# A change to a kernel

A Trainium2 kernel in Tile. Each change is traced through the code before it is run; then its result is given, and at the end why.

## The inputs

From the reference program:

~~~python
D_MODEL = 1024
BATCH = 1
SEQ = 512
DEPTH = 1
MEM_LEN = 256
MIX_WIDTH = D_MODEL
GDN_HEADS = 4
GDN_HEAD_DIM = 128
GDN_WIDTH = GDN_HEADS * GDN_HEAD_DIM
CFM_WIDTH = MIX_WIDTH - GDN_WIDTH
GDN_SHORT_CONV = 4
CHUNK = 64
CFM_KERNEL = 31
XATTN_HEADS = 4
XATTN_HEAD_DIM = D_MODEL // XATTN_HEADS
D_FF = 2816
FFN_CONV = 3
EPS = 1e-6
IN_COLS = 4 * GDN_WIDTH + 2 * GDN_HEADS + 2 * CFM_WIDTH
DEPTH_2 = 2
N_A_LAYERS = DEPTH_2 // 2
N_B_LAYERS = DEPTH_2 - N_A_LAYERS
RET_HEADS = 4
RET_QK_DIM = 256
RET_V_DIM = 512
RET_WIDTH = RET_HEADS * RET_V_DIM
RET_QK_WIDTH = RET_HEADS * RET_QK_DIM
RET_CHUNK = 128
ROPE_BASE = 10000.0
SB_HEADS = 8
SB_QK_DIM = 128
SB_V_DIM = 256
SB_QK_WIDTH = SB_HEADS * SB_QK_DIM
SB_WIDTH = SB_HEADS * SB_V_DIM
SB_BLOCK = 128
_drawn_inputs = setup_inputs
def setup_inputs(seed=0):
    out = dict(first_inputs(seed))
    for name, value in second_inputs(seed + 1).items():
        if name != "x":
            out[name + "_2"] = value
    return out
def setup_inputs(seed=0):
    import zlib
    import numpy as np
    out = dict(_drawn_inputs(seed))
    spreads = {}
    factors = {'cfm_ln_b': 3.114,
     'ffn_conv_b': 2.749,
     'ret_norm_post_2': 5.823,
     'kv_norm_2': 6.609,
     'sb_norm_pre_2': 6.175,
     'sb_norm_post_2': 6.991}
    for name, (base, spread) in spreads.items():
        noise = np.random.default_rng([zlib.crc32(name.encode()), seed]).standard_normal(out[name].shape)
        drawn = base * np.exp(spread * noise) if base else spread * noise
        out[name] = __import__('jax').numpy.asarray(drawn.astype(out[name].dtype))
    for name, factor in factors.items():
        out[name] = (out[name] * factor).astype(out[name].dtype)
    return out
~~~

## The kernel

This version passes the check below. Parts that the changes do not touch are left out, as marked.

~~~python
import math
from collections import deque
from contextlib import ExitStack
import numpy as np
import concourse.bass as bass
import concourse.tile as tile
from concourse import mybir
F32 = mybir.dt.float32
F32R = mybir.dt.float32r
I32 = mybir.dt.int32
AF = mybir.ActivationFunctionType
ALU = mybir.AluOpType
PSUM = bass.MemoryType.PSUM
P = 128
T = 512
NTB = 4
D = 1024
NKB = 8
EPS = 1e-6
MEM = 256
GH = 4
FF = 2816
NFF = FF // P
RSQRT_MAGIC_NEG = 1597463007 - 2147483648
_COLS = {}
# ... lines 26 to 31 left out
NCOL = _ncol
_KCOLS = {}
# ... lines 34 to 38 left out
NKC = _nk
# ... lines 40 to 42 left out
    def put(n, a):
        k[:, _KCOLS[n][0]:_KCOLS[n][1]] = a
# ... lines 45 to 67 left out
def lay_a(w, starts):
    K = w.shape[0]
    return np.ascontiguousarray(np.stack(
        [w[:, s:s + P].reshape(K // P, P, P).transpose(1, 0, 2).reshape(P, K) for s in starts]))
def lay_b(w, order):
    return np.ascontiguousarray(np.stack(
        [w[kg * 256:kg * 256 + 256, c:c + 512].reshape(2, P, 512).transpose(1, 0, 2).reshape(P, 1024)
         for kg, c in order]))
def lay_all(inp):
    f = {n: np.asarray(a) for n, a in inp.items()}
    col = lambda v: v.reshape(-1, P).T
    w_in = f["w_in"][0]
    o = {}
# ... lines 81 to 106 left out
    o["r_vg"] = lay_b(rw, [(k, b + h * 512) for h in range(4) for b in (2048, 4096) for k in range(4)])
    o["r_out"] = lay_b(f["ret_w_out_2"][0], [(2 * h + k, c) for h in range(4) for k in range(2) for c in (0, 512)])
    kv, sw = f["w_kv_2"], f["sb_w_in_2"][0]
    qk = []
# ... lines 111 to 114 left out
    o["s_v"] = lay_b(kv, [(k, 1024 + p * 512) for p in range(4) for k in range(4)])
    o["s_out"] = lay_b(f["sb_w_out_2"][0], [(2 * p + k, c) for p in range(4) for k in range(2) for c in (0, 512)])
    cols = {
        "convw": f["gdn_conv_w"][0].reshape(4, 12, P).transpose(2, 1, 0).reshape(P, 48),
        "gnorm": col(f["gdn_norm_g"][0]),
        "cfmw": f["cfm_dw_w"][0].reshape(31, 4, P).transpose(2, 1, 0).reshape(P, 124),
        "cfmb": col(f["cfm_dw_b"][0]), "lng": col(f["cfm_ln_g"][0]), "lnb": col(f["cfm_ln_b"][0]),
        "fcw": f["ffn_conv_w"][0].reshape(3, 44, P).transpose(2, 1, 0).reshape(P, 132),
        "fcb": col(f["ffn_conv_b"][0]), "kvn": col(f["kv_norm_2"]), "sbn": col(f["sb_norm_pre_2"][0]),
        "g0": col(f["norm_g"][0, 0]), "g2": col(f["norm_g"][0, 2]), "g4": col(f["norm_g"][0, 4]),
        "memg": col(f["mem_norm_g"][0]), "retg": col(f["ret_norm_pre_2"][0]),
        "alog": np.broadcast_to(f["gdn_a_log"][0], (P, 4)), "dtb": np.broadcast_to(f["gdn_dt_bias"][0], (P, 4)),
    }
# ... lines 128 to 130 left out
class Fill:
    def __init__(self):
        self.q = deque()
        self.cost = None
    def add(self, g):
        self.q.append(g)
    def take(self, us):
        while us > 0 and self.q:
            if self.cost is None:
                self.cost = next(self.q[0])
            us -= self.cost
            self.cost = next(self.q[0], None)
            if self.cost is None:
                self.q.popleft()
    def drain(self):
        self.take(1e9)
def run(g):
    for _ in g:
        pass
def block_kernel(ctx, tc, i, out, upto=5):
    nc = tc.nc
    PE, ACT, DVE, GP = nc.tensor, nc.scalar, nc.vector, nc.gpsimd
    ctx.enter_context(tc.manual_schedule(engines={mybir.EngineType.PE, mybir.EngineType.Activation, mybir.EngineType.DVE}))
    const = ctx.enter_context(tc.tile_pool(name="const", bufs=1))
    wp = ctx.enter_context(tc.tile_pool(name="w", bufs=1))
    xp = ctx.enter_context(tc.tile_pool(name="x", bufs=1))
    up = ctx.enter_context(tc.tile_pool(name="u", bufs=1))
    sp = ctx.enter_context(tc.tile_pool(name="s", bufs=1))
    pp = ctx.enter_context(tc.tile_pool(name="ps", bufs=1, space=PSUM))
    NU, NW, NRAW, FI = 44, 6, 3, 1
    NC = {1: 40, 2: 16, 4: 16, 6: 4, 8: 8, 16: 4}
    def U(shape=(P, 512), dt=F32, name="u"):
        return up.tile(list(shape), dt, tag="u", bufs=NU, name=name)
    def UR(name, n=512):
        return U((P, n), F32R, name + "h"), U((P, n), F32R, name + "l")
    def H4(name):
        return up.tile([P, D], F32, tag="h", bufs=4, name=name)
    def ACC(name="acc"):
        return pp.tile([P, 512], F32, tag="acc", bufs=5, name=name)
    def AUX(name="aux", shape=(P, 512)):
        return pp.tile(list(shape), F32, tag="aux", bufs=3, name=name)
    def col(shape, name="c"):
        return sp.tile(list(shape), F32, tag="c%d" % int(np.prod(shape[1:])), bufs=NC[int(np.prod(shape[1:]))], name=name)
    cols = const.tile([P, NCOL], F32, name="cols")
    kc = const.tile([P, NKC], F32, name="kc")
    eps = const.tile([P, 1], F32, name="eps")
    GP.memset(eps, EPS)
    def load_h(engs):
        h = [H4("h%d" % tb) for tb in range(NTB)]
        for tb in range(NTB):
            engs[tb].dma_start(h[tb], i["x"][tb * P:(tb + 1) * P, :])
        return h
    def C(n, k=None):
        a, b = _COLS[n]
        return cols[:, a:b] if k is None else cols[:, a + k:a + k + 1]
    def K(n, a0=0, a1=None):
        a, b = _KCOLS[n]
        return kc[:, a + a0:(b if a1 is None else a + a1)]
    ident = K("ident")
    V = {}
    def f32(ap):
        return ap.bitcast(F32) if ap.dtype != F32 else ap
    class Two:
        def __init__(self, tiles, n):
            self.n, self.t = n, [a.rearrange("p (k c) -> p k c", k=n) for a in tiles]
        def __getitem__(self, d):
            return self.t[d[1] // self.n][d[0], d[1] % self.n, d[2]]
    class Stream:
        def __init__(self):
            self.todo, self.raw, self.ready = deque(), deque(), deque()
        def add(self, srcs, view, scale=None):
            for s in srcs:
                self.todo.append((s, view, scale))
        def load(self, n=NRAW):
            while self.todo and len(self.raw) < n:
                src, view, scale = self.todo.popleft()
                raw = wp.tile([P, 1024], F32, tag="raw", bufs=NRAW, name="raw")
                nc.sync.dma_start(raw, src)
                self.raw.append((raw, view, scale))
        def prep(self, n, spare=False):
            while len(self.ready) < n and (self.raw or self.todo):
                self.load(1)
                raw, view, scale = self.raw.popleft()
                if spare:
                    hi, lo = ([U(dt=F32R, name="wspare") for _ in range(2)] for _ in range(2))
                else:
                    hi = wp.tile([P, 1024], F32R, tag="whi", bufs=NW, name="whi")
                    lo = wp.tile([P, 1024], F32R, tag="wlo", bufs=NW, name="wlo")
                at = lambda a, q: a[q.start // 512][:, q.start % 512:(q.stop - 1) % 512 + 1] if spare else a[:, q]
                w = 1024 // len(scale) if scale else 512 if spare else 1024
                for k in range(1024 // w):
                    q = slice(k * w, (k + 1) * w)
                    if scale is None:
                        ACT.copy(at(hi, q), raw[:, q])
                        DVE.tensor_tensor(at(lo, q), raw[:, q], f32(at(hi, q)), op=ALU.subtract)
                    else:
                        ACT.activation(at(hi, q), raw[:, q], AF.Copy, scale=scale[k])
                        DVE.scalar_tensor_tensor(at(lo, q), raw[:, q], scale[k], f32(at(hi, q)), op0=ALU.mult, op1=ALU.subtract)
                if spare:
                    self.ready.append((Two(hi, 4), Two(lo, 4)))
                else:
                    c = P if view == "a" else 512
                    self.ready.append((hi.rearrange("p (k c) -> p k c", c=c), lo.rearrange("p (k c) -> p k c", c=c)))
                self.load()
        def __call__(self, ahead=2):
            self.prep(1)
            w = self.ready.popleft()
            self.prep(ahead)
            return w
    W = Stream()
    def split(src, hi, lo):
        ACT.copy(hi, src)
        DVE.tensor_tensor(lo, src, f32(hi), op=ALU.subtract)
    def mm3(ps, a, b, start, stop):
        PE.matmul(ps, a[0], b[0], start=start, stop=False)
        PE.matmul(ps, a[0], b[1], start=False, stop=False)
        PE.matmul(ps, a[1], b[0], start=False, stop=stop)
    def kx(t, k):
        return t[0][:, k, :], t[1][:, k, :]
    def cut(t, a, b):
        return t[0][:, a:b], t[1][:, a:b]
    def dense_a(ps, w, x, cs=slice(None)):
        for k in range(NKB):
            if k % 2 == 0:
                yield 1.3
            mm3(ps[:, cs], kx(w, k), (x[0][:, k, cs], x[1][:, k, cs]), k == 0, k == NKB - 1)
    def tokens_b(ps, nk, lhs, kgs=None, ahead=2):
        for kg in (range(nk // 2) if kgs is None else kgs):
            w = W(ahead)
            for tb in range(len(ps)):
                yield 1.3
                for k in range(2):
                    kk = 2 * kg + k
                    mm3(ps[tb], lhs(kk, tb), kx(w, k), kk == 0, kk == nk - 1)
    def xl(x):
        return lambda k, tb: (x[0][:, k, tb * P:(tb + 1) * P], x[1][:, k, tb * P:(tb + 1) * P])
    def rsqrt(x, n, a, b, name="rs", x1=None):
        v, hx, y, q = (col([P, n], name + "_" + c) for c in "vhyq")
        if x1 is not None:
            DVE.tensor_tensor(q, x, x1, op=ALU.add)
            x = q
# ... lines 272 to 278 left out
        for _ in range(3):
# ... lines 280 to 286 left out
    def rsqrt_act(s, a, name):
        y, m, q, r = (col([P, 1], name + "_" + c) for c in "ymqr")
        ACT.activation(y, s, AF.Abs_reciprocal_sqrt, scale=a, bias=eps)
        DVE.tensor_scalar(m, s, -0.5 * a, -0.5 * EPS, op0=ALU.mult, op1=ALU.add)
        DVE.tensor_scalar(q, y, y, m, op0=ALU.mult, op1=ALU.mult)
        DVE.scalar_tensor_tensor(r, q, 1.5, y, op0=ALU.add, op1=ALU.mult)
        return r
    def halves(ap):
        return [ap[:, 0:512], ap[:, 512:1024]]
# ... lines 296 to 300 left out
                    PE.transpose(pt[:, q, t * P:(t + 1) * P],
                                 hs2[t][(kb + q) // 4][:, ((kb + q) % 4) * P:((kb + q) % 4 + 1) * P], ident)
            if gcol is None:
                d = (slice(None), slice(kb, kb + 2), slice(c0, c0 + 256))
                split(pt, x[0][d], x[1][d])
            else:
                for q in range(2):
                    d = (slice(None), kb + q, slice(c0, c0 + 256))
                    ACT.activation(x[0][d], pt[:, q, :], AF.Copy, scale=C(gcol, kb + q))
                for q in range(2):
                    d = (slice(None), kb + q, slice(c0, c0 + 256))
                    DVE.scalar_tensor_tensor(x[1][d], pt[:, q, :], C(gcol, kb + q), f32(x[0][d]),
                                             op0=ALU.mult, op1=ALU.subtract)
            yield
    def new_x(name, n=T):
        return (xp.tile([P, NKB, n], F32R, tag="xhi", name=name + "hi"),
                xp.tile([P, NKB, n], F32R, tag="xlo", name=name + "lo"))
    def gload(ap, name):
        g = [U(name=name + "a"), U(name=name + "b")]
        for k in range(2):
            nc.sync.dma_start(g[k], ap[k * 512:(k + 1) * 512].partition_broadcast(P))
        return g
    class Boundary:
        def __init__(self, g, gcol, name, last):
            self.g, self.gcol, self.name, self.last = g, gcol, name, last
            self.hs, self.steps, self.parts, self.sums = {}, {}, {}, {}
            self.x = None
        def pre(self, tb, k, y):
            yg = U(name="yg")
            s = col([P, 1], self.name + "ys")
            ACT.activation(U(name="junk"), y, AF.Square, accum_out=s)
            DVE.tensor_tensor(yg, y, self.g[k], op=ALU.mult)
            self.parts[tb, k] = yg, s
        def rms(self, s):
            t = col([P, 1], self.name + "t")
            DVE.tensor_tensor(t, s[0], s[1], op=ALU.add)
            return rsqrt_act(t, 1.0 / D, self.name)
        def add(self, tb):
            yg, s = zip(*(self.parts.pop((tb, k)) for k in range(2)))
            r = self.rms(s)
            for k, hh in enumerate(halves(V["h"][tb])):
                DVE.scalar_tensor_tensor(hh, yg[k], r, hh, op0=ALU.mult, op1=ALU.add)
                if self.last:
                    nc.sync.dma_start(out[tb * P:(tb + 1) * P, k * 512:(k + 1) * 512], hh)
        def squares(self, tb):
            self.sums[tb] = [col([P, 1], self.name + "s") for _ in range(2)]
            for k, hh in enumerate(halves(V["h"][tb])):
                ACT.activation(U(name="junk"), hh, AF.Square, accum_out=self.sums[tb][k])
        def norm(self, tb):
            self.scaled(tb, self.rms(self.sums.pop(tb)), tb < 3)
        def rows(self, products):
            for tb, g in enumerate(products):
                next(g)
                if tb == 3 and not self.last:
                    self.turn(0)
                next(g, None)
                if tb == 3 and not self.last:
                    self.squares(2)
                self.add(tb)
                if not self.last:
                    if tb != 2:
                        self.squares(tb)
                    if tb == 3:
                        self.norm(2)
                    if tb != 2:
                        self.norm(tb)
        def scaled(self, tb, r, dve=False):
            h = halves(V["h"][tb])
            self.hs[tb] = hs = [U(name=self.name + "_hs") for _ in range(2)]
            if dve:
                DVE.tensor_scalar(hs[0], h[0], r, None, op0=ALU.mult)
            else:
                ACT.activation(hs[0], h[0], AF.Copy, scale=r)
            DVE.tensor_scalar(hs[1], h[1], r, None, op0=ALU.mult)
        def turn(self, hf, n=4):
            if self.x is None:
                self.x = new_x(self.name)
            if hf not in self.steps:
                self.steps[hf] = turn_pair([self.hs.pop(2 * hf), self.hs.pop(2 * hf + 1)], self.x, hf * 256,
                                           self.gcol, self.name)
            for _ in range(n):
                next(self.steps[hf], None)
    def first_blocks(bd):
        bd.turn(0)
        ws, ps = [], []
        for q in range(4):
            ws.append(W(1))
            ps.append(ACC("first"))
            run(dense_a(ps[q], ws[q], bd.x, slice(0, 256)))
            if q == 2:
                bd.turn(1, 3)
        bd.turn(1)
        W.prep(2)
        for q in range(4):
            run(dense_a(ps[q], ws[q], bd.x, slice(256, 512)))
            yield ps[q]
    def begin_half(lhs, nk, name):
        ps = [ACC(name + "y0") for _ in range(NTB)]
        return ps, tokens_b(ps, nk, lhs, ahead=3)
    def out_half_then_tok(lhs, nk, bd, name, ys=None, first=None):
        ps, g = first if first is not None else begin_half(lhs, nk, name)
        run(g)
        W.prep(3)
        y0 = []
        for tb in range(NTB):
            if ys is None:
                y0.append(U(name=name + "ys"))
                ACT.copy(y0[tb], ps[tb])
            else:
                y0.append(ys[0][tb])
                DVE.tensor_tensor(y0[tb], y0[tb], ps[tb], op=ALU.add)
        W.prep(nk // 2)
        ws = [W(0) for q in range(nk // 2)]
        ACT.activation(col([P, 1], "warm"), eps, AF.Abs_reciprocal_sqrt)
        for tb in range(NTB):
            bd.pre(tb, 0, y0[tb])
        if not bd.last:
            W.prep(NW - nk // 2)
            W.prep(3, True)
        def product(tb):
            p1 = ACC(name + "y1")
            for kk in range(nk):
                mm3(p1, lhs(kk, tb), kx(ws[kk // 2], kk % 2), kk == 0, kk == nk - 1)
                if kk == nk // 2 - 1:
                    yield
            if ys is not None:
                DVE.tensor_tensor(ys[1][tb], ys[1][tb], p1, op=ALU.add)
                p1 = ys[1][tb]
            bd.pre(tb, 1, p1)
        bd.rows(product(tb) for tb in range(NTB))
    def stage1():
        h = [H4("h%d" % tb) for tb in range(NTB)]
        V["h"] = h
        def load_row(tb):
            nc.sync.dma_start(h[tb], i["x"][tb * P:(tb + 1) * P, :])
        ACT.activation(col([P, 1], "warm"), eps, AF.Abs_reciprocal_sqrt)
        load_row(0)
        load_row(1)
        nc.scalar.dma_start(kc[:, 0:P], i["kc"][:, 0:P])
        nc.scalar.dma_start(cols, i["cols"])
        W.load(1)
        load_row(2)
        W.load(2)
        load_row(3)
        W.load(3)
        wab = U((P, 64), F32, "wab")
        nc.sync.dma_start(wab, i["w_ab"])
        nc.sync.dma_start(kc[:, P:], i["kc"][:, P:])
        bd = Boundary(None, "g0", "x1", False)
        def first_norm(tb):
            s = [col([P, 1], "x1s") for _ in range(2)]
            for k, hh in enumerate(halves(h[tb])):
                ACT.activation(U(name="junk"), hh, AF.Square, accum_out=s[k])
            bd.scaled(tb, bd.rms(s), tb == 1)
        first_norm(0)
        first_norm(1)
        W.prep(1)
        bd.turn(0)
        W.prep(3)
        first_norm(2)
        first_norm(3)
        wab2 = U((P, 128), F32R, "wab2")
        wv = wab2.rearrange("p (k two c) -> p k two c", two=2, c=8)
        split(wab.rearrange("p (k c) -> p k c", c=8), wv[:, :, 0, :], wv[:, :, 1, :])
        cf, ca = [None] * 4, [None] * 4
        tapq = deque()
        def taps(n):
            for _ in range(min(n, len(tapq))):
                b, d = tapq.popleft()
                DVE.scalar_tensor_tensor(ca[b][:, d:], cf[b][:, :T - d], C("cfmw", b * 31 + 30 - d), ca[b][:, d:],
                                         op0=ALU.mult, op1=ALU.add)
        def glu(b, pa, pb):
            sg = U(name="cfs")
            ACT.activation(sg, pb, AF.Sigmoid)
            c = U(name="cfc")
            DVE.tensor_tensor(c, pa, sg, op=ALU.mult)
            a = U(name="cfacc")
            ACT.activation(a, c, AF.Identity, scale=C("cfmw", b * 31 + 30), bias=C("cfmb", b))
            cf[b], ca[b] = c, a
            if b % 2:
                tapq.extend((b - q, d) for d in range(1, 31) for q in (1, 0))
        pss = []
        for n, ps in enumerate(first_blocks(bd)):
            pss.append(ps)
            if n % 2:
                glu(n // 2, *pss[-2:])
        x = bd.x
        def cfm_blk(b):
            pa, pb = ACC("cfa"), ACC("cfb")
            yield from dense_a(pa, W(), x)
            yield from dense_a(pb, W(), x)
            glu(b, pa, pb)
        sab = U(name="sab")
        def logits():
            pab = AUX("pab")
            for k in range(NKB):
                for e in range(2):
                    PE.matmul(pab[0:16, :], wab2[:, k * 16:(k + 1) * 16], x[e][:, k, :], start=(k + e == 0),
                              stop=(k + e == NKB))
            ACT.copy(sab[0:16, :], pab[0:16, :])
        gd = const.tile([P, 18, 16], F32, name="gd")
# ... lines 502 to 504 left out
        def decay1():
# ... lines 506 to 516 left out
            ACT.activation(T0, T0, AF.Exp)
            ea = col([P, 4], "ea")
            ACT.activation(ea, C("alog"), AF.Exp)
            yield
# ... lines 521 to 531 left out
        def decay2():
            pg = AUX("pgc", (P, 32))
            PE.matmul(pg[:, 0:16], K("cum"), G, start=True, stop=True)
            PE.matmul(pg[:, 16:32], K("ones"), G, start=True, stop=True)
            DVE.tensor_copy(GC, pg[:, 0:16])
            DVE.tensor_tensor(KD, pg[:, 16:32], GC, op=ALU.subtract)
            DVE.tensor_copy(EGL, pg[:, 16:32])
        def decays(c):
            for hd in range(4):
                ACT.activation(hv(E[c])[:, hd, :], hv(E[c])[:, hd, :], AF.Exp, bias=one(LB, c, hd))
        def decay3():
            decays(2)
            decays(3)
            ACT.activation(KD, KD, AF.Exp)
            ACT.activation(BG, GC, AF.Exp)
            ACT.activation(EGL, EGL, AF.Exp)
            DVE.tensor_tensor(BG, BG, BR, op=ALU.mult)
            DVE.tensor_tensor(KD, KD, RK, op=ALU.mult)
# ... lines 550 to 552 left out
        def conv4(e, hd):
            ps = ACC("qkv")
            yield from dense_a(ps, W(), x)
            blk = e * 4 + hd
            a = U(name="qkva")
            ACT.activation(a, ps, AF.Copy, scale=C("convw", blk * 4 + 3))
            for d in range(1, 4):
                DVE.scalar_tensor_tensor(a[:, d:], ps[:, :T - d], C("convw", blk * 4 + 3 - d), a[:, d:],
                                         op0=ALU.mult, op1=ALU.add)
            raws[e][hd] = a
        def silu(e, hd):
            ACT.activation(raws[e][hd], raws[e][hd], AF.Silu)
        def hv(t):
            return t.rearrange("p (h c) -> p h c", h=4)
        def one(a, c, hd):
            return a[:, c * 4 + hd:c * 4 + hd + 1]
        def bch(a, c, n=P):
            return a[:, c * 4:c * 4 + 4].unsqueeze(2).broadcast_to((P, 4, n))
        def rows(src, c, name):
            pr = AUX(name)
            for hd in range(4):
                PE.transpose(pr[:, hd * P:(hd + 1) * P], one(src, c, hd).broadcast_to((P, P)), ident)
            return pr
        def by_rows(e, hd):
            pt = AUX("byr")
            for c in range(4):
                PE.transpose(hv(pt)[:, c, :], raws[e][hd][:, c * P:(c + 1) * P], ident)
            if e:
                kr[hd] = U(name="kr")
                ACT.copy(kr[hd], pt)
            junk = U(name="junk")
            for c in range(4):
                ACT.activation(hv(junk)[:, c, :], hv(pt)[:, c, :], AF.Square, accum_out=one(KS if e else QS, c, hd))
        gate = []
        def gate_tok():
            ws = []
            for tb in range(NTB):
                ps = ACC("gate")
                for kk in range(8):
                    if tb == 0 and kk % 2 == 0:
                        ws.append(W(1))
                    yield 0.65
                    mm3(ps, xl(x)(kk, tb), kx(ws[kk // 2], kk % 2), kk == 0, kk == 7)
                gate.append(U(name="gate"))
                ACT.activation(gate[tb], ps, AF.Silu)
        b4 = lambda a, n=4: a.unsqueeze(1).broadcast_to((P, n, a.shape[1]))
        def lengths():
            DVE.tensor_copy(RK, rsqrt(KS, 16, 1.0, EPS, "l2"))
            DVE.tensor_scalar(QE, QS, EPS * P, EPS * EPS * P, op0=ALU.mult, op1=ALU.add)
            DVE.tensor_tensor(BR, BE, RK, op=ALU.mult)
        E = [None] * 4
        def decay_rows(c):
            pr = rows(GC, c, "gcr")
            e = U(name="E")
            DVE.tensor_tensor(hv(e), hv(pr), b4(K("neg")), op=ALU.add)
            E[c] = e
        d1 = decay1()
        logits()
        for n in range(8):
            run(conv4(n % 2, n // 2))
            if n == 0:
                next(d1)
            else:
                silu((n - 1) % 2, (n - 1) // 2)
            taps(2)
            if n == 1:
                run(d1)
            elif n:
                by_rows(n % 2, n // 2 - 1)
# ... lines 622 to 626 left out
        by_rows(0, 3)
        run(conv4(2, 0))
        by_rows(1, 3)
        lengths()
        silu(2, 0)
        ACT.activation(LB, RK, AF.Ln)
        DVE.tensor_tensor(LB, LB, GC, op=ALU.subtract)
        run(conv4(2, 1))
        decays(0)
        decays(1)
        F = Fill()
# ... lines 638 to 642 left out
        M = [H4("M%d" % k) for k in range(2)]
        half = lambda t, c: t[c // 2][:, (c % 2) * 512:(c % 2) * 512 + 512]
        def cs(c):
            return slice(c * P, (c + 1) * P)
        for c in range(4):
            pk = AUX("kk")
            for hd in range(4):
                PE.matmul(hv(pk)[:, hd, :], kh[hd][:, cs(c)], kh[hd][:, cs(c)], start=True, stop=True)
            pb = rows(BR, c, "br")
            um = U(name="U")
# ... lines 653 to 655 left out
            for hd in range(4):
                PE.matmul(hv(pq)[:, hd, :], kh[hd][:, cs(c)], qh[hd][:, cs(c)], start=True, stop=True)
            at = U(name="AT")
            DVE.tensor_tensor(at, pq, E[c], op=ALU.mult)
# ... lines 660 to 680 left out
        def turn_back():
            for c in range(4):
                pm = AUX("mt")
                for hd in range(4):
                    PE.transpose(hv(pm)[:, hd, :], hv(half(Ti, c))[:, hd, :], ident)
                ACT.copy(half(M, c), pm)
# ... lines 687 to 690 left out
        for lv in range(6):
            s = 2 << lv
            even = lambda a: a.rearrange("p (b two s) -> p b two s", two=2, s=s)[:, :, 0, :]
            X = []
            for pr in range(2):
                pl = ACC("lt")
                plv = pl.rearrange("p (c h m) -> p c h m", c=2, h=4)
                for q in range(2):
                    for hd in range(4):
                        PE.matmul(plv[:, q, hd, :], hv(Um[pr * 2 + q])[:, hd, :],
                                  even(hv(half(Ti, pr * 2 + q))[:, hd, :]), start=True, stop=True)
                xx = U(name="X")
                DVE.tensor_tensor(xx.rearrange("p (h m) -> p h m", m=64), pl.rearrange("p (h m) -> p h m", m=64),
# ... lines 704 to 709 left out
            for pr in range(2):
                px = AUX("tx")
                pxv = px.rearrange("p (c h m) -> p c h m", c=2, h=4)
                for q in range(2):
                    for hd in range(4):
                        PE.matmul(pxv[:, q, hd, :], hv(half(M, pr * 2 + q))[:, hd, :], X[pr][:, q, hd, :], start=True, stop=True)
                te = Ti[pr].rearrange("p (hb two s) -> p hb two s", two=2, s=s)[:, :, 0, :]
                DVE.tensor_tensor(te, te, px.rearrange("p (hb s) -> p hb s", s=s), op=ALU.subtract)
# ... lines 718 to 722 left out
            if lv > 2:
                next(mem_norm, None)
        F.take(1)
        kd, kbg, bv, qg, wT, pvn = ({} for _ in range(6))
        def keys(c):
            if c:
                kbg[c] = U(name="kbg")
                for hd in range(4):
                    DVE.tensor_scalar(hv(kbg[c])[:, hd, :], kr[hd][:, cs(c)], one(BG, c, hd), None, op0=ALU.mult)
            if c < 3:
                kd[c] = U(name="kd")
                for hd in range(4):
                    DVE.tensor_scalar(hv(kd[c])[:, hd, :], kr[hd][:, cs(c)], one(KD, c, hd), None, op0=ALU.mult)
        def values(c):
            pv = AUX("vt")
            for hd in range(4):
                PE.transpose(hv(pv)[:, hd, :], vh[hd][:, cs(c)], ident)
            bv[c] = U(name="bv")
            for hd in range(4):
                ACT.activation(hv(bv[c])[:, hd, :], hv(pv)[:, hd, :], AF.Copy, scale=one(BE, c, hd))
        def queries(c):
            pr = rows(GC, c, "gcr")
            qg[c] = U(name="qg")
            ACT.activation(qg[c], pr, AF.Exp)
            for hd in range(4):
                DVE.tensor_tensor(hv(qg[c])[:, hd, :], hv(qg[c])[:, hd, :], qh[hd][:, cs(c)], op=ALU.mult)
        def wmat(c):
            pw = AUX("w")
            for hd in range(4):
                PE.matmul(hv(pw)[:, hd, :], hv(kbg[c])[:, hd, :], hv(half(M, c))[:, hd, :], start=True, stop=True)
            wT[c] = U(name="wT")
            ACT.activation(wT[c], pw, AF.Copy, scale=-1.0)
        def vnew(c):
            pvn[c] = ACC("vn")
            for hd in range(4):
                PE.matmul(hv(pvn[c])[:, hd, :], hv(half(M, c))[:, hd, :], hv(bv[c])[:, hd, :], start=(hd == 0),
                          stop=(c == 0 and hd == 3))
        keys(0)
        values(0)
# ... lines 762 to 769 left out
        S = None
        for c in range(4):
# ... lines 772 to 781 left out
            if c < 3:
# ... lines 783 to 787 left out
                for hd in range(4):
                    PE.matmul(hv(pS)[:, hd, :], hv(kd[c])[:, hd, :], hv(vn)[:, hd, :], start=True, stop=True)
                if c:
                    DVE.tensor_tensor(Sn, Sn, pS, op=ALU.add)
                else:
                    DVE.tensor_copy(Sn, pS)
            for hd in range(4):
                PE.matmul(hv(po)[:, hd, :], hv(AT[c])[:, hd, :], hv(vn)[:, hd, :], start=(c == 0 and hd == 0), stop=(hd == 3))
            S = Sn
            if c < 2:
# ... lines 798 to 810 left out
            if c == 2:
                xm, kT, v = tuple(Two([up.tile([P, 1024], F32R, tag="h", bufs=4, name="xm") for _ in range(2)], 4)
                                   for _ in range(2)), [], {}
                turn = turn_pair(ms, xm, 0, "memg", "xm")
                next(turn)
        F.take(1)
        next(turn)
        ron = rsqrt(SSQ, 16, 1.0 / P, QE, "on")
        F.take(1)
        next(turn)
        F.take(1)
        next(turn)
        F.add(memory_k(xm, kT))
        F.add(memory_v(xm, v))
        oT = [None] * 4
        def gated(c):
            for hd in range(4):
                o = hv(osb[c])[:, hd, :]
                DVE.scalar_tensor_tensor(o, o, one(ron, c, hd), hv(gate[c])[:, hd, :], op0=ALU.mult, op1=ALU.mult)
# ... lines 830 to 841 left out
        def cfm_finish():
            mv = col([P, 4, 2], "lnmv")
            pts = []
            for tb in range(NTB):
# ... lines 846 to 849 left out
                ACT.copy(cn, pt)
                st = col([P, 6], "lnst")
                DVE.bn_stats(st, cn)
                DVE.bn_aggr(mv[:, tb, :], st)
                pts.append(cn)
            r = rsqrt(mv[:, :, 1], 4, 1.0, EPS, "ln")
            nb = col([P, 4], "lnnb")
            DVE.scalar_tensor_tensor(nb, mv[:, :, 0], -1.0, r, op0=ALU.mult, op1=ALU.mult)
            W.prep(4)
            for tb in range(NTB):
                ACT.activation(pts[tb], pts[tb], AF.Identity, scale=r[:, tb:tb + 1], bias=nb[:, tb:tb + 1])
# ... lines 861 to 871 left out
        cT = []
        def lhs(k, tb):
            if k < 4:
                return kx(oT[tb], k)
            return cut(cT[k - 4], tb * P, (tb + 1) * P)
        first = [ACC("woy0") for _ in range(NTB)]
        F.add(tokens_b(first, 8, lhs, (0, 1), 3))
        while tapq:
            taps(1)
# ... lines 881 to 884 left out
        V["h"] = load_h([nc.sync] * 4)
        return lhs, kT, v, (first, tokens_b(first, 8, lhs, (2, 3), 3))
    def memory_rows():
        ms, s = [], col([P, 2], "mems")
        for mb in range(2):
            m = [U(name="mema"), U(name="memb")]
# ... lines 891 to 893 left out
        def norm():
            q = [col([P, 2], "memq") for _ in range(2)]
            for mb in range(2):
                for k in range(2):
                    ACT.activation(U(name="junk"), ms[mb][k], AF.Square, accum_out=q[k][:, mb:mb + 1])
            yield
            r = rsqrt(q[0], 2, 1.0 / D, EPS, "mem", x1=q[1])
            yield
            for mb in range(2):
                for k in range(2):
                    ACT.activation(ms[mb][k], ms[mb][k], AF.Copy, scale=r[:, mb:mb + 1])
            yield
        return ms, norm()
    def memory_k(x, kT):
        for b in range(0, 8, 2):
            kh, kl = UR("mk")
            ps = ACC("mk")
            for q in range(2):
                w = W()
                for us in dense_a(ps[:, q * MEM:(q + 1) * MEM], w, x):
                    yield us / 2
            split(ps, kh, kl)
            for q in range(2):
                kT.append((kh[:, q * MEM:(q + 1) * MEM], kl[:, q * MEM:(q + 1) * MEM]))
    def memory_v(x, v):
        for hf in range(2):
            ps = [ACC("mv") for _ in range(2)]
            yield from tokens_b(ps, 8, xl(x))
            for mb in range(2):
                v[mb, hf] = UR("mv")
                split(ps[mb], *v[mb, hf])
    def stage2(bd, kT, v):
        q = {}
        oT = {}
        def evac_q(b, ps):
            q[b] = UR("xq")
            split(ps, *q[b])
        def qblk(b):
            ps = ACC("xq")
            run(dense_a(ps, W(), bd.x))
            evac_q(b, ps)
        prob = {}
        def scores(hd):
            scs, nms = [], []
            for t2 in range(2):
                sc = AUX("xsc")
                scv = sc.rearrange("p (t m) -> p t m", t=2)
                for t1 in range(2):
                    tb = t2 * 2 + t1
                    for e in range(2):
                        mm3(scv[:, t1, :], cut(q[hd * 2 + e], tb * P, (tb + 1) * P), kT[hd * 2 + e], e == 0, e == 1)
                mx = col([P, 2], "mx")
                DVE.tensor_reduce(mx, scv, axis=mybir.AxisListType.X, op=ALU.max)
                nm = col([P, 2], "nm")
                DVE.tensor_scalar(nm, mx, -1.0 / 16, None, op0=ALU.mult)
                scs.append(scv)
                nms.append(nm)
            for t2 in range(2):
                sm = col([P, 2], "sm")
                p = U(name="p").rearrange("p (t m) -> p t m", t=2)
                for t1 in range(2):
# ... lines 955 to 960 left out
        pts = {}
        def turn(hd):
            pt_ = [UR("pt") for _ in range(2)]
            for mb in range(2):
                pt = AUX("xpt")
                for tb in range(NTB):
                    PE.transpose(pt[:, tb * P:(tb + 1) * P], prob[hd, tb // 2][:, tb % 2, mb * P:(mb + 1) * P], ident)
                split(pt, *pt_[mb])
            pts[hd] = pt_
        def pv(hd):
            for e in range(2):
                po = AUX("xo")
                c0 = (hd % 2) * 256 + e * P
                for mb in range(2):
                    mm3(po, cut(v[mb, hd // 2], c0, c0 + P), pts[hd][mb], mb == 0, mb == 1)
                o = UR("xo")
                split(po, *o)
                oT[hd * 2 + e] = o
        for b, ps in enumerate(first_blocks(bd)):
            evac_q(b, ps)
        lhs = lambda k, tb: cut(oT[k], tb * P, (tb + 1) * P)
        scores(0)
        qblk(4)
        turn(0)
        qblk(5)
        pv(0)
        scores(1)
        qblk(6)
        turn(1)
        qblk(7)
        pv(1)
        scores(2)
        first = begin_half(lhs, 8, "xo")
        scores(3)
        turn(2)
        F = Fill()
        F.add(first[1])
        F.take(5)
        turn(3)
        F.take(1)
        pv(2)
        F.take(4)
        pv(3)
        return lhs, first
    def stage3(bx, bd):
        parts = (12, 10)
        m = {}
        def evac(e, b, ps):
            blk = e * NFF + b
            a = U(name="upc")
            ACT.activation(a, ps, AF.Identity, scale=C("fcw", blk * 3 + 2), bias=C("fcb", blk))
            for d in range(1, 3):
                DVE.scalar_tensor_tensor(a[:, d:], ps[:, :T - d], C("fcw", blk * 3 + 2 - d), a[:, d:],
                                         op0=ALU.mult, op1=ALU.add)
            return a
        def glu(b, c0, c1):
            ACT.activation(c0, c0, AF.Silu)
            DVE.tensor_tensor(c0, c0, c1, op=ALU.mult)
            m[b] = UR("m")
            split(c0, *m[b])
        def up(b):
            cc = []
            for e in range(2):
                ps = ACC("up")
                run(dense_a(ps, W(), bx.x))
                cc.append(evac(e, b, ps))
            glu(b, *cc)
        cc = []
        for n, ps in enumerate(first_blocks(bx)):
            cc.append(evac(n % 2, n // 2, ps))
            if n % 2:
                glu(n // 2, *cc[-2:])
        n0 = parts[0]
        for b in range(2, n0 + 1):
            up(b)
        ys = []
        lhs = lambda k, tb: cut(m[k], tb * P, (tb + 1) * P)
        for hf in range(2):
            ps = [ACC("dn") for _ in range(NTB)]
            run(tokens_b(ps, n0, lhs))
            yh = [U(name="fy") for _ in range(NTB)]
            for tb in range(NTB):
                ACT.copy(yh[tb], ps[tb])
            ys.append(yh)
        for b in range(n0 + 1, NFF):
            up(b)
        lhs1 = lambda k, tb: cut(m[n0 + k], tb * P, (tb + 1) * P)
        out_half_then_tok(lhs1, parts[1], bd, "dn", ys=ys)
    def out_add(ys, lhs, name):
        W.prep(4)
        ws = [W(0) for q in range(4)]
        W.prep(2)
        for tb in range(NTB):
            for hf in range(2):
                ps = ACC(name + "y")
                for kk in range(4):
                    yield 0.65
                    mm3(ps, lhs(kk, tb), kx(ws[(kk // 2) * 2 + hf], kk % 2), kk == 0, kk == 3)
                if ys[hf][tb] is None:
                    ys[hf][tb] = U(name=name + "ys")
                    ACT.copy(ys[hf][tb], ps)
                else:
                    DVE.tensor_tensor(ys[hf][tb], ys[hf][tb], ps, op=ALU.add)
    def packed(name):
        u = [UR(name), UR(name), UR(name, 256)]
        return [cut(u[0], 0, 512), cut(u[1], 0, 384), cut(u[2], 0, 256), cut(u[1], 384, 512)]
    def stage4(bx, bd):
        cosT, sinT = U(name="cos"), U(name="sin")
        nc.sync.dma_start(cosT, i["rope"][:, 0:512])
        nc.sync.dma_start(sinT, i["rope"][:, 512:1024])
        ys = [[None] * NTB, [None] * NTB]
        qk = {}
        def rope(e, p1, p2):
            r = []
            for f1, f2, op in ((cosT, sinT, ALU.subtract), (sinT, cosT, ALU.add)):
                a, b = U(name="ra"), U(name="rb")
                DVE.tensor_tensor(a, p1, f1, op=ALU.mult)
                DVE.tensor_tensor(b, p2, f2, op=ALU.mult)
                DVE.tensor_tensor(a, a, b, op=op)
                r.append(UR("rq"))
                split(a, *r[-1])
            qk[e] = r
        def av(v, sc, on):
            mv = col([P, 4, 2], "rmv")
            for tb in range(NTB):
                po = AUX("ro")
                for j in range(tb + 1):
                    c0 = (tb - j) * P
                    mm3(po, cut(sc[j], c0, c0 + P), v[j], j == 0, j == tb)
                o = U(name="ron")
                ACT.copy(o, po)
                st = col([P, 6], "rst")
                DVE.bn_stats(st, o)
                DVE.bn_aggr(mv[:, tb, :], st)
                on.append(o)
            r = rsqrt(mv[:, :, 1], 4, 1.0, EPS, "rln")
            nb = col([P, 4], "rnb")
            DVE.scalar_tensor_tensor(nb, mv[:, :, 0], -1.0, r, op0=ALU.mult, op1=ALU.mult)
            for tb in range(NTB):
                ACT.activation(on[tb], on[tb], AF.Identity, scale=r[:, tb:tb + 1], bias=nb[:, tb:tb + 1])
        def gated(o, gps):
            sg = U(name="rsg")
            ACT.activation(sg, gps, AF.Silu)
            DVE.tensor_tensor(o, o, sg, op=ALU.mult)
        def turn(o, oT):
            pt = AUX("rot")
            for q in range(4):
                PE.transpose(pt[:, q * P:(q + 1) * P], o[:, q * P:(q + 1) * P], ident)
            t = UR("ro")
            split(pt, *t)
            oT.append([a.rearrange("p (k t) -> p k t", k=4) for a in t])
        def qk_heads(hd, between):
            for e in range(2):
                p = []
                for f in range(2):
                    p.append(ACC("rq"))
                    run(dense_a(p[f], W(), bx.x))
                    between(e * 2 + f)
                if e:
                    W.prep(4)
                rope(e, *p)
        kept = None
        for hd in range(4):
            dt = U(name="rd")
            nc.sync.dma_start(dt, i["rd"][hd])
            if hd == 0:
                p = []
                for n, ps in enumerate(first_blocks(bx)):
                    p.append(ps)
                    if n % 2:
                        rope(n // 2, *p[-2:])
            else:
                o_, oT_ = on, []
                qk_heads(hd, lambda n: [turn(o_[k], oT_) for k in ((0, 1), (2, 3), (), ())[n]])
                if hd < 3:
                    run(out_add(ys, lambda k, tb, oT_=oT_: kx(oT_[tb], k), "ro"))
                else:
                    kept = oT_
            vps = [ACC("rv") for _ in range(NTB)]
            run(tokens_b(vps, 8, xl(bx.x)))
            v = []
            for tb in range(NTB):
                v.append(UR("rv"))
                split(vps[tb], *v[tb])
            sc = packed("rs")
            for j in range(NTB):
                n = T - j * P
                ps = AUX("rsc")
                for e in range(2):
                    mm3(ps[:, :n], cut(qk[1][e], j * P, (j + 1) * P), cut(qk[0][e], j * P, T), e == 0, e == 1)
                s = U(name="rsd")
                DVE.tensor_tensor(s[:, :n], ps[:, :n], dt[:, :n], op=ALU.mult)
                split(s[:, :n], *sc[j])
            on = []
            gps = [ACC("rg") for _ in range(NTB)]
            g = tokens_b(gps, 8, xl(bx.x))
            for _ in range(5):
                next(g)
            av(v, sc, on)
            run(g)
            for tb in range(NTB):
                gated(on[tb], gps[tb])
        oT = []
        lhs = lambda k, tb: kx(kept[tb], k) if k < 4 else kx(oT[tb], k - 4)
        first = begin_half(lhs, 8, "ro")
        F = Fill()
        F.add(first[1])
        F.take(5)
        for tb in range(NTB):
            turn(on[tb], oT)
            F.take(1.3)
        out_half_then_tok(lhs, 8, bd, "ro", ys=ys, first=first)
    def stage5(bx, bd):
        sc = 128 ** -0.5
# ... lines 1175 to 1177 left out
        def evac(e, ps):
            qk[e] = UR("sq")
            split(ps, *qk[e])
        for p in range(4):
# ... lines 1182 to 1184 left out
            else:
                for e in range(4):
                    ps = ACC("sqk")
                    run(dense_a(ps, W(), bx.x))
                    evac(e, ps)
                if p < 3:
                    run(out_add(ys, lhs, "so"))
                else:
                    kept = lhs
            wr, wts, sgs, oT = {}, {}, {}, []
            def zed(hd):
                wr[hd] = []
                for tb in range(NTB):
                    L = (tb + 1) * P
                    z = AUX("z")
                    mm3(z[:, :L], cut(qk[2 + hd], tb * P, L), cut(qk[hd], 0, L), True, True)
                    n, b = U(name="sn"), U(name="sb")
                    ACT.activation(n[:, :L], z[:, :L], AF.Sigmoid, scale=-sc)
# ... lines 1203 to 1209 left out
                    wr[hd].append(b)
            def turn(hd):
                wts[hd] = packed("sw")
                for j in range(NTB):
                    pt = AUX("wt")
                    for tb in range(j, NTB):
                        PE.transpose(pt[:, (tb - j) * P:(tb - j + 1) * P], wr[hd][tb][:, j * P:(j + 1) * P], ident)
                    split(pt[:, :T - j * P], *wts[hd][j])
            def gblk(g):
                ps = ACC("sg")
                run(dense_a(ps, W(), bx.x))
                sg = U(name="ssg")
                ACT.activation(sg, ps, AF.Sigmoid)
                DVE.tensor_tensor(sg, sg, ps, op=ALU.mult)
                sgs[g] = sg
# ... lines 1225 to 1230 left out
                        PE.matmul(po[:, j * P:], a[0], w[0], start=j == 0, stop=False)
                        PE.matmul(po[:, j * P:], a[0], w[1], start=False, stop=False)
                        PE.matmul(po[:, j * P:], a[1], w[0], start=False, stop=j == 3)
                    sg = sgs[hd * 2 + e]
                    DVE.tensor_tensor(sg, sg, po, op=ALU.mult)
                    o = UR("so")
                    split(sg, *o)
                    oT.append(o)
            vps = [ACC("sv") for _ in range(NTB)]
            g = tokens_b(vps, 8, xl(bx.x))
            if p == 0:
                for _ in range(5):
                    next(g)
            zed(0)
            run(g)
            v = []
            for tb in range(NTB):
                v.append(UR("sv"))
                split(vps[tb], *v[tb])
            turn(0)
            zed(1)
            gblk(0)
            gblk(1)
            pv(0)
            turn(1)
            gblk(2)
            gblk(3)
            pv(1)
            lhs = lambda k, tb, oT=oT: cut(oT[k], tb * P, (tb + 1) * P)
        last = lambda k, tb: (kept if k < 4 else lhs)(k % 4, tb)
        out_half_then_tok(last, 8, bd, "so", ys=ys)
    kvn = [C("kvn", k) for k in range(8)]
    sbn = [C("sbn", k) for k in range(8)]
    def weight_order():
        W.add(i["w_in"][0:4], "a")
        W.add([i["w_in"][8 + 3 * hd + e] for hd in range(4) for e in range(2)], "a")
        W.add([i["w_in"][8 + 3 * hd + 2] for hd in range(4)], "a")
        W.add(i["w_in"][4:8], "a")
        W.add(i["w_gate"], "b")
        W.add(i["xa_k"], "a")
        W.add(i["xa_v"], "b")
        for q in range(8):
            W.add([i["w_out"][q]], "b", [C("gnorm", 0)] * 2 if q % 4 < 2 else None)
        W.add(i["xa_q"], "a")
        W.add(i["xa_o"], "b")
        W.add(i["f_up"][0:26], "a")
        W.add(i["f_dn"][0:12], "b")
        W.add(i["f_up"][26:44], "a")
        W.add(i["f_dn"][12:22], "b")
        for hd in range(4):
            W.add(i["r_qk"][hd * 4:hd * 4 + 4], "a")
            if hd in (1, 2):
                W.add(i["r_out"][(hd - 1) * 4:hd * 4], "b")
            W.add(i["r_vg"][hd * 8:hd * 8 + 8], "b")
        W.add([i["r_out"][8 + 2 * q + hf] for hf in range(2) for q in range(4)], "b")
        for p in range(4):
            for e in range(4):
                W.add([i["s_qk"][p * 4 + e]], "a", kvn if e < 2 else sbn)
            if p in (1, 2):
                W.add(i["s_out"][p * 4 - 4:p * 4], "b")
            for k in range(4):
                W.add([i["s_v"][p * 4 + k]], "b", kvn[2 * k:2 * k + 2])
            W.add(i["s_g"][p * 4:p * 4 + 4], "a", sbn)
        W.add([i["s_out"][8 + 2 * q + hf] for hf in range(2) for q in range(4)], "b")
    weight_order()
    lhs, kT, v, first = stage1()
    b1 = Boundary(gload(i["norm_g"][1], "gp"), "g2", "x2", upto == 1)
    out_half_then_tok(lhs, 8, b1, "wo", first=first)
    if upto < 2:
        return
    lhs, first = stage2(b1, kT, v)
    b2 = Boundary(gload(i["norm_g"][3], "gp"), "g4", "x3", upto == 2)
    out_half_then_tok(lhs, 8, b2, "xo", first=first)
    if upto < 3:
        return
    b3 = Boundary(gload(i["norm_g"][5], "gp"), "retg", "x4", upto == 3)
    stage3(b2, b3)
    if upto < 4:
        return
    b4 = Boundary(gload(i["ret_post"][0], "gp"), None, "x5", upto == 4)
    stage4(b3, b4)
    if upto < 5:
        return
    b5 = Boundary(gload(i["sb_post"][0], "gp"), None, "x6", True)
    stage5(b4, b5)
def kernel(**inputs):
    import concourse.bacc as _bacc
    from concourse.bass_utils import run_bass_kernel_spmd as _run
    nc = _bacc.Bacc("TRN2", target_bir_lowering=False, num_devices=1)
    arrays, args = {}, {}
    for name, a in lay_all(inputs).items():
        arrays[f"in_{name}_dram"] = a
        args[name] = nc.dram_tensor(f"in_{name}_dram", a.shape, mybir.dt.from_np(a.dtype), kind="ExternalInput").ap()
    out = nc.dram_tensor("out_0_dram", (T, D), F32, kind="ExternalOutput").ap()
    with tile.TileContext(nc) as tc, ExitStack() as ctx:
        block_kernel(ctx, tc, args, out)
    r = _run(nc, [arrays], core_ids=[0])
    return r.results[0]["out_0_dram"].reshape(1, T, D)
~~~

## The check

Each version is built for the chip and then run in the instruction-level simulator with its race detector on. The run must end, and the outputs must be finite and agree with the reference within bounds. A version can fail by a data race, a semaphore race, a deadlock, NaN or inf, wrong values, a read of memory that it has not written, or a refusal by the build. The simulator fills memory that was never written with NaN and refuses most reads of bytes that still belong to an earlier tile. Tile gives a tile its slot at its first write; tiles of one tag take their slots in the order in which the code first writes them, while other ready work may be reordered; a deadlock over slots is found when the kernel is built.

## Change 1, to the kernel above

~~~diff
--- before.py
+++ after.py
@@ -350,10 +350,13 @@
             self.scaled(tb, self.rms(self.sums.pop(tb)), tb < 3)
         def rows(self, products):
             for tb, g in enumerate(products):
-                next(g)
                 if tb == 3 and not self.last:
-                    self.turn(0)
-                next(g, None)
+                    for _ in range(2):
+                        next(g)
+                    for _ in range(4):
+                        self.turn(0, 1)
+                        next(g, None)
+                run(g)
                 if tb == 3 and not self.last:
                     self.squares(2)
                 self.add(tb)
@@ -400,7 +403,12 @@
     def out_half_then_tok(lhs, nk, bd, name, ys=None, first=None):
         ps, g = first if first is not None else begin_half(lhs, nk, name)
         run(g)
-        W.prep(3)
+        W.prep(nk // 2)
+        ws = [W(0) for q in range(nk // 2)]
+        if not bd.last:
+            W.prep(NW - nk // 2 - 1)
+            W.prep(2, True)
+        ACT.activation(col([P, 1], "warm"), eps, AF.Abs_reciprocal_sqrt)
         y0 = []
         for tb in range(NTB):
             if ys is None:
@@ -409,19 +417,15 @@
             else:
                 y0.append(ys[0][tb])
                 DVE.tensor_tensor(y0[tb], y0[tb], ps[tb], op=ALU.add)
-        W.prep(nk // 2)
-        ws = [W(0) for q in range(nk // 2)]
-        ACT.activation(col([P, 1], "warm"), eps, AF.Abs_reciprocal_sqrt)
         for tb in range(NTB):
             bd.pre(tb, 0, y0[tb])
         if not bd.last:
-            W.prep(NW - nk // 2)
-            W.prep(3, True)
+            W.prep(3)
         def product(tb):
             p1 = ACC(name + "y1")
             for kk in range(nk):
                 mm3(p1, lhs(kk, tb), kx(ws[kk // 2], kk % 2), kk == 0, kk == nk - 1)
-                if kk == nk // 2 - 1:
+                if kk % 2 and kk > nk - 8 and kk < nk - 1:
                     yield
             if ys is not None:
                 DVE.tensor_tensor(ys[1][tb], ys[1][tb], p1, op=ALU.add)
@@ -1055,7 +1059,7 @@
                 ps = ACC(name + "y")
                 for kk in range(4):
                     yield 0.65
-                    mm3(ps, lhs(kk, tb), kx(ws[(kk // 2) * 2 + hf], kk % 2), kk == 0, kk == 3)
+                    mm3(ps, lhs(kk, tb), kx(ws[hf * 2 + kk // 2], kk % 2), kk == 0, kk == 3)
                 if ys[hf][tb] is None:
                     ys[hf][tb] = U(name=name + "ys")
                     ACT.copy(ys[hf][tb], ps)
@@ -1117,7 +1121,7 @@
                     run(dense_a(p[f], W(), bx.x))
                     between(e * 2 + f)
                 if e:
-                    W.prep(4)
+                    W.prep(3)
                 rope(e, *p)
         kept = None
         for hd in range(4):
@@ -1280,14 +1284,14 @@
         for hd in range(4):
             W.add(i["r_qk"][hd * 4:hd * 4 + 4], "a")
             if hd in (1, 2):
-                W.add(i["r_out"][(hd - 1) * 4:hd * 4], "b")
+                W.add([i["r_out"][(hd - 1) * 4 + q] for q in (0, 2, 1, 3)], "b")
             W.add(i["r_vg"][hd * 8:hd * 8 + 8], "b")
         W.add([i["r_out"][8 + 2 * q + hf] for hf in range(2) for q in range(4)], "b")
         for p in range(4):
             for e in range(4):
                 W.add([i["s_qk"][p * 4 + e]], "a", kvn if e < 2 else sbn)
             if p in (1, 2):
-                W.add(i["s_out"][p * 4 - 4:p * 4], "b")
+                W.add([i["s_out"][p * 4 - 4 + q] for q in (0, 2, 1, 3)], "b")
             for k in range(4):
                 W.add([i["s_v"][p * 4 + k]], "b", kvn[2 * k:2 * k + 2])
             W.add(i["s_g"][p * 4:p * 4 + 4], "a", sbn)
~~~

### Trace

1. The diff, hunk by hunk.
- `rows`: the tb 3 product is interleaved with four `turn(0, 1)` steps; other products are run whole. Touches PE order, tag "acc", `turn_pair` tiles, tags "xhi"/"xlo".
- `out_half_then_tok` head: `W.prep(nk // 2)`, `ws`, `W.prep(NW - nk // 2 - 1)` and a spare `W.prep(2, True)` move ahead of the y0 evacuation. Touches "whi"/"wlo" (6 slots), "raw" (3), "u" (44).
- Tail: after `bd.pre(tb, 0, ...)`, a non-spare `W.prep(3)` replaces the spare one. The yield condition changes.
- `out_add`: index becomes `ws[hf * 2 + kk // 2]`.
- `qk_heads`: `W.prep(4)` becomes `W.prep(3)`.
- `weight_order`: `r_out` and `s_out` groups are queued in the order (0, 2, 1, 3).

2. `out_add` indices. `lay_b` order for `r_out` is k outer, c inner, so within a head entry q = 2k + hf. Queued (0, 2, 1, 3), `ws` = [(k0,c0), (k1,c0), (k0,c512), (k1,c512)]. `ws[hf * 2 + kk // 2]`: hf 0, kk 0..1 gives ws[0] = (k0,c0); hf 0, kk 2..3 gives ws[1] = (k1,c0); hf 1, kk 3 gives ws[3] = (k1,c512). Each block meets its own rows and columns. `s_out` has the same layout and permutation.

3. `W.prep(3)` in `qk_heads` prepares one block fewer. `out_add` calls `W.prep(4)` itself and `W()` calls `prep(1)`, so the order of pops is unchanged.

4. Yield count. For nk = 8: kk odd, kk > 0, kk < 7 gives kk = 1, 3, 5, three yields. For nk = 10: kk > 2, kk < 9 gives 3, 5, 7, three yields. At tb 3 two hard `next(g)` calls take two yields. The loop then runs: turn step 1, third yield; turn step 2, generator finishes with `bd.pre(3, 1, p1)`; steps 3 and 4 meet an exhausted generator with default None. No StopIteration escapes. `turn(0, 1)` pops `hs[0]` and `hs[1]` once, written by `norm(0)` and `norm(1)` at tb 0 and 1. The later `bd.turn(0)` in `first_blocks` finds the four steps taken, as before.

5. Do the "whi"/"wlo" slots suffice for nk = 8 (boundaries "wo", "xo", "ro")? `ws` takes four slots, w0..w3, held until the matmuls of `product(3)`. `W.prep(6 - 4 - 1)` = `W.prep(1)` makes A, the fifth slot. `W.prep(2, True)` makes B in four "u" tiles. `W.prep(3)` makes C, the sixth slot. Ready holds [A, B, C]; the count is 4 + 2 = 6. The slots taken belonged to first-half weights, freed by matmuls already issued in `run(g)`. In `first_blocks`, q = 0, 1 pop A and B with no new prep; q = 2 pops C and prepares D, q = 3 prepares E. By then w0..w3 are released; A, C, D, E and one more from `W.prep(2)` make five. The count fits.

6. The same count for nk = 10, the call `out_half_then_tok(lhs1, parts[1], bd, "dn", ys=ys)` with `parts[1]` = 10. Is `bd.last` true there? `b3` is built with `upto == 3` and `upto` is 5, so it is false and both `if not bd.last` blocks run.
- `W.prep(5)` and five `W(0)` pops: w0..w4, all non-spare, five slots. Ready is empty afterwards, since `prep` was never asked for more than 5 and the blocks come from `f_dn[17:22]`.
- `W.prep(6 - 5 - 1)` = `W.prep(0)`: nothing.
- `W.prep(2, True)`: two spares, eight "u" tiles. Ready length 2.
- `W.prep(3)`: one non-spare, the sixth slot.
Total 5 + 1 = 6. The suspicion of a seventh "whi" tile before the products does not hold. The old code reached the same total with one non-spare then two spares.

7. Is the spare view right for its new position? Spare tiles are `Two(hi, 4)`, view "a" with 4 k-blocks of 128 per tile. The spare is now the second ready block (nk = 8) or the first two (nk = 10). All are among the first four blocks of the next stage, `xa_q`, `f_up`, `r_qk`, `s_qk`, all view "a", read through `kx(w, k)`. With `kvn` as scale, w = 128 and `at` maps q = 640:768 to tile 1, columns 128:256. That is k-block 5.

8. After nk = 10, `first_blocks` in stage4: ready [S1, S2, C]. q = 2 pops C, prepares D; q = 3 pops D, prepares E; `W.prep(2)` prepares F. Live non-spare: C, D, E, F, four of six. D's slot comes from w0, released by product matmuls earlier in the PE order.

9. Tag "u", 44 slots, at the dn boundary. The spares are now first written before the `bd.pre(tb, 0, ...)` calls. Live at that point: `m[12..21]` 20 tiles, `ys` 8, gain `g` 2, spares 8: 38. `pre(tb, 0)` writes a junk tile, freed after its own ACT, and `yg` four times: 42, with `ys[0][tb]` released after its `yg` is written, so the live set stays near 38 to 40. The old code had the same set after its spares. Products then add `yg`, junk and `hs`, freeing `ys[1][tb]` and both `yg` per row: row 0 adds 1 + 2 and frees 1 + 2. The peak stays under 44. The transient peak moves up only during `pre`: 38 + 1 junk + 1 yg = 40 at tb 0, and level after.

10. Tag "u" at nk = 8 boundaries. The old code held four spare tiles (ready 2 to 3); the new one holds four (ready 1 to 2), written before the y0 copies. At "wo": y0 4, yg up to 4, g 2, spare 4, `kT` 8, `v` 8, `oT` and `cT` about 16, whose lines are left out. Old peak in `pre`, without spares: 34 + 4 y0 + yg and junk 2 = 40. New: 44, if `oT` and `cT` are 8 "u" tiles each. In detail: 34 + 4 spares = 38; four y0 copies give 42; at `pre(0, 0)` junk is 43, `yg` 44, then y0[0] and junk free. At tb 1..3 the level repeats. This reaches the limit and does not exceed it. The junk slot and the `yg` slot need no later instruction to free them. At "ro": `kept` 8, `oT` 8, `ys` 8, g 2, spares 4, cos/sin released: about 30. At "xo": `oT` 16, g 2, spare 4, y0 4.

11. PSUM. `ps` holds four "acc" slots until the y0 copies, which now come after the weight splits on ACT and DVE; those splits depend on no product matmul. `p1` takes the fifth slot. During the interleave `p1` stays open while `turn_pair` transposes run; its tile allocation is left out. A live tile has its own bank, and the old code also ran the turn inside the open group at tb 3. `new_x` needs the old x released; its readers precede these products.

12. Weighing. Indices, yields and weight slots close in steps 2 to 8. The riskiest new access is the spare write in `W.prep(2, True)` ahead of y0 at "wo", where the "u" count in step 10 comes to 44 of 44 on an estimate of unseen tiles; `DVE.tensor_tensor(yg, y, self.g[k], ...)` frees y0 row by row and closes it. One extra live tile would give a slot deadlock at build. The forecast is a pass.

Verdict before the run: it passes the check (chance of passing: 66 in 100).

### Result

The version passed the check.

## Why change 1 passed

A near version deadlocked:

~~~text
DeadlockException: Deadlock detected!
Tile woys_3182 (needed by I-3183, InstTensorCopy from kernel.py::415) is waiting for a slot of tag 'u' of pool 'u' (bufs=44); all of that tag's slots are held by ch_2893, ch_2916, ch_2933, ch_2958, cl_2894, cl_2917, cl_2934, cl_2959, gpa_3078, gpb_3079, mkh_2409, mkh_2517, mkh_2586, mkh_2655, mkl_2410, mkl_2518, mkl_2587, mkl_2656, mvh_2864, mvh_2868, mvh_2994, mvh_2998, mvl_2865, mvl_2869, mvl_2995, mvl_2999, oh_2435, oh_2460, oh_2487, ol_2436, ol_2461, ol_2488, wspare_3150, wspare_3151, wspare_3152, wspare_3153, wspare_3160, wspare_3161, wspare_3162, wspare_3163, wspare_3170, wspare_3171, ws [cut]
[cut]
~~~

From that version to this one:

~~~diff
--- before.py
+++ after.py
@@ -405,7 +405,8 @@
         run(g)
         W.prep(nk // 2)
+        ws = [W(0) for q in range(nk // 2)]
         if not bd.last:
-            W.prep(nk // 2 + 3, True)
-        ws = [W(0) for q in range(nk // 2)]
+            W.prep(NW - nk // 2 - 1)
+            W.prep(2, True)
         ACT.activation(col([P, 1], "warm"), eps, AF.Abs_reciprocal_sqrt)
         y0 = []
@@ -419,4 +420,6 @@
         for tb in range(NTB):
             bd.pre(tb, 0, y0[tb])
+        if not bd.last:
+            W.prep(3)
         def product(tb):
             p1 = ACC(name + "y1")
~~~

The rule comes from the code and the check: tag "u" has `NU` = 44 slots, handed out in write order. A write that finds every slot held by tiles that only work waiting behind that write frees is a build deadlock.

The tightest place is the "wo" boundary, where spare weights are now written before the `woys` copies. A spare block costs four "u" tiles. The near version's `W.prep(nk // 2 + 3, True)` made three blocks, 12 tiles. Its message lists 8 `ch`/`cl`, 2 `gp`, 8 `mk`, 8 `mv` and 6 `oh`/`ol`, which is 32. The 12 `wspare` tiles (list cut) make 44, so `woys_3182` gets no slot. The spares are last read in the next stage, the gains in `bd.pre`, and further products wait for "acc" slots that the copies free. No program was built.

Here `W.prep(NW - nk // 2 - 1)` puts one block in "whi"/"wlo", `W.prep(2, True)` makes one spare block, and the later `W.prep(3)` takes the sixth "whi" slot. The peak is 32 + 4 spares + 4 `woys` + junk + `yg` = 42. It is 44 if a fourth `oh`/`ol` pair is still held; `product(0)` had likely released that pair in the near run. Both counts fit. The pass settles nothing about the chip (not run).

The trace in hindsight. Step 10 decided it: it counted tag "u" at "wo", the place where the near version stopped. One sentence of step 12 is false: a single extra live tile would not have deadlocked, because the junk tile is freed by its own `AF.Square` activation and `yg` can then take that slot. Step 10 rested on left-out lines for `oT` and `cT`: the message confirms 8 `ch`/`cl` tiles but lists 6 `oh`/`ol`, so its base of 34 is either exact, with one pair already released, or two too high. Steps 4 and 11 rested on the left-out body of `turn_pair` for the number of steps and the PSUM tile. The pass settles that the "u" count fits at every boundary and that the interleaved turn neither deadlocks nor races in the simulator.

To carry over. When a weight prefetch into a shared tag is moved ahead of the copies that evacuate PSUM into the same tag, count the tiles of that tag live at the first copy, four per spare block here, and check that the copies and the first tiles after them still get slots without waiting on later work.
